# A change to a kernel

A Trainium2 kernel in Tile. Each change is traced through the code before it is run; then its result is given, and at the end why.

## The inputs

From the reference program:

~~~python
D_MODEL = 1024
BATCH = 1
SEQ = 512
DEPTH = 1
CONV_WIDTH = 512
CONV_K = 31
HGRN_HEADS = 4
HGRN_DK = 128
HGRN_DV = 128
HGRN_KW = HGRN_HEADS * HGRN_DK
HGRN_VW = HGRN_HEADS * HGRN_DV
CHUNK = 64
MEM_LEN = 256
XA_HEADS = 4
XA_HEAD_DIM = D_MODEL // XA_HEADS
N_GROUPS = 4
EXPERTS_PER_GROUP = 8
N_EXPERTS = N_GROUPS * EXPERTS_PER_GROUP
TOP_K = 2
D_FF = 512
EPS = 1e-6
ROUTER_BIAS_SCALE = 0.01
_COLS = (CONV_WIDTH, CONV_WIDTH, HGRN_KW, HGRN_KW, HGRN_VW, HGRN_VW, D_MODEL, D_MODEL)
IN_COLS = sum(_COLS)
SPLITS = [sum(_COLS[:i]) for i in range(1, len(_COLS))]
kernel_name = 'hybrid_conv_hgrn2_xattn_hmoe_layer'
_drawn_inputs = setup_inputs
def setup_inputs(seed: int = 0) -> dict:
    key = jax.random.key(seed)
    ks = iter(jax.random.split(key, 32))
    def nrm(shape, fan_in):
        return jax.random.normal(next(ks), shape, jnp.float32) * (fan_in ** -0.5)
    def gain(shape):
        return 1.0 + 0.02 * jax.random.normal(next(ks), shape, jnp.float32)
    def small(shape, scale):
        return scale * jax.random.normal(next(ks), shape, jnp.float32)
    L = DEPTH
    return {
        'x': jax.random.normal(next(ks), (BATCH, SEQ, D_MODEL), jnp.float32),
        'mem': jax.random.normal(next(ks), (BATCH, MEM_LEN, D_MODEL), jnp.float32),
        'norm_mix_g': gain((L, D_MODEL)),
        'w_in': nrm((L, D_MODEL, IN_COLS), D_MODEL),
        'conv_w': nrm((L, CONV_K, CONV_WIDTH), CONV_K),
        'conv_b': small((L, CONV_WIDTH), 0.02),
        'conv_ln_g': gain((L, CONV_WIDTH)),
        'conv_ln_b': small((L, CONV_WIDTH), 0.02),
        'conv_w_out': nrm((L, CONV_WIDTH, D_MODEL), CONV_WIDTH),
        'hgrn_lb_logits': small((L + 1, HGRN_KW), 0.5),
        'hgrn_onorm_g': gain((L, HGRN_DV)),
        'hgrn_w_out': nrm((L, HGRN_VW, D_MODEL), HGRN_VW),
        'w_mix_out': nrm((L, D_MODEL, D_MODEL), D_MODEL),
        'norm_xa_g': gain((L, D_MODEL)),
        'norm_mem_g': gain((L, D_MODEL)),
        'xa_w_q': nrm((L, D_MODEL, D_MODEL), D_MODEL),
        'xa_w_k': nrm((L, D_MODEL, D_MODEL), D_MODEL),
        'xa_w_v': nrm((L, D_MODEL, D_MODEL), D_MODEL),
        'xa_w_o': nrm((L, D_MODEL, D_MODEL), D_MODEL),
        'norm_ffn_g': gain((L, D_MODEL)),
        'router_group_w': nrm((L, D_MODEL, N_GROUPS), D_MODEL),
        'router_group_b': small((L, N_GROUPS), ROUTER_BIAS_SCALE),
        'router_expert_w': nrm((L, D_MODEL, N_EXPERTS), D_MODEL),
        'router_expert_b': small((L, N_EXPERTS), ROUTER_BIAS_SCALE),
        'moe_w_gate': nrm((L, N_EXPERTS, D_MODEL, D_FF), D_MODEL),
        'moe_w_up': nrm((L, N_EXPERTS, D_MODEL, D_FF), D_MODEL),
        'moe_w_down': nrm((L, N_EXPERTS, D_FF, D_MODEL), D_FF),
        'final_norm_g': gain((D_MODEL,)),
    }
def setup_inputs(seed=0):
    import zlib
    import numpy as np
    out = dict(_drawn_inputs(seed))
    spreads = {}
    factors = {'norm_mix_g': 3.029,
     'conv_b': 2.827,
     'conv_ln_g': 12.345,
     'conv_ln_b': 14.28,
     'hgrn_onorm_g': 5.244,
     'norm_xa_g': 8.0,
     'norm_mem_g': 4.897,
     'router_group_b': 44.264,
     'router_expert_b': 38.504,
     'final_norm_g': 9.73,
     'norm_ffn_g': 8.0}
    for name, (base, spread) in spreads.items():
        noise = np.random.default_rng([zlib.crc32(name.encode()), seed]).standard_normal(out[name].shape)
        drawn = base * np.exp(spread * noise) if base else spread * noise
        out[name] = jnp.asarray(drawn.astype(out[name].dtype))
    for name, factor in factors.items():
        out[name] = (out[name] * factor).astype(out[name].dtype)
    return out
~~~

## The kernel

This version passes the check below. Parts that the changes do not touch are left out, as marked.

~~~python
from contextlib import ExitStack
import numpy as np
import concourse.bacc as bacc
import concourse.bass as bass
import concourse.tile as tile
from concourse import bass_utils, mybir
from concourse._compat import with_exitstack
from concourse.bass import ds
F32 = mybir.dt.float32
F32R = mybir.dt.float32r
BF16 = mybir.dt.bfloat16
I32 = mybir.dt.int32
U8 = mybir.dt.uint8
AF = mybir.ActivationFunctionType
OP = mybir.AluOpType
AX = mybir.AxisListType
PSUM = bass.MemoryType.PSUM
SP, ACT, DVE = mybir.EngineType.SP, mybir.EngineType.Activation, mybir.EngineType.DVE
# ... lines 19 to 21 left out
D = 1024
NB = 4
# ... lines 24 to 27 left out
NE = 32
FF = 512
LEVELS = (64, 32, 16, 8, 4, 2, 1)
NST = 4
# ... lines 32 to 53 left out
def pe_cost(out, kw):
    n = free_size(out)
    if kw.get("lhsT") is not None and kw["lhsT"].dtype == F32R:
        return 0.42 * n if n >= 256 else 213
    return 1.68 * n if kw.get("lhsT") is not None else 110
@with_exitstack
def tile_layer(ctx, tc, x, mem, norm_mix_g, w_in, conv_w, conv_b, conv_ln_g, conv_ln_b, conv_w_out,
# ... lines 61 to 67 left out
    V, S, G, PE = meters
# ... lines 69 to 76 left out
    const = ctx.enter_context(tc.tile_pool(name="const", bufs=1))
    keep = ctx.enter_context(tc.tile_pool(name="keep", bufs=1))
    pool = ctx.enter_context(tc.tile_pool(name="pool", bufs=3))
    psum = ctx.enter_context(tc.tile_pool(name="psum", bufs=8, space=PSUM))
    ctx.enter_context(tc.manual_schedule())
    def unit(name, dt=F32):
        return pool.tile([128, 2048], dt, name=name, tag="u", bufs=16)
    def side(name):
        return pool.tile([128, 1024], F32, name=name, tag="x", bufs=2)
    def q4(name, dt=F32, tag="o"):
        return pool.tile([128, 1024], dt, name=name, tag=tag, bufs=4 if tag == "o" else 3)
    def bank(name):
        return psum.tile([128, 512], F32, name=name, tag="b")
    plan = []
    def plan_t(w, c0, ncols, nk):
        for c in range(c0, c0 + ncols, 256):
            for k in range(0, nk, 4):
                plan.append((w, k, 4, c, 256))
    def plan_n(w, c0, ncols):
        for c in range(c0, c0 + ncols, 512):
            for k in range(0, 8, 2):
                plan.append((w, k, 2, c, 512))
    raws, splits, used = [], [], [0]
    RAW, SPL, WIDE = 4, 3, 16
    extra = []
    def push_raw():
        i = len(raws)
        w, k, nk, c, n = plan[i]
        if i < WIDE:
            if i % 2 == 0:
                raws.append(unit("raw2"))
            else:
                raws.append(raws[i - 1])
# ... lines 110 to 115 left out
        raw = pool.tile([128, 1024], F32, name="raw", tag="raw", bufs=2)
        nc.sync.dma_start(out=raw.rearrange("p (k c) -> p k c", k=nk),
                          in_=w[k * 128:(k + nk) * 128, c:c + n].rearrange("(k p) c -> p k c", p=128))
        raws.append(raw)
    def push_split(lo_eng=None):
# ... lines 121 to 124 left out
        hi, lo = q4("wh", F32R, "wh"), q4("wl", F32R, "wl")
        raw = raws[i][:, i % 2 * 1024:][:, :1024] if i < WIDE else raws[i]
        S.copy(out=hi, in_=raw)
        (lo_eng or (V if i < WIDE and i % 2 else G)).tensor_tensor(out=lo, in0=raw, in1=hi.bitcast(F32), op=OP.subtract)
        splits.append(tuple(t.rearrange("p (k c) -> p k c", k=nk) for t in (hi, lo)))
# ... lines 130 to 153 left out
    def step(t):
        try:
            t[1] = next(t[0]) or 0
# ... lines 157 to 160 left out
    def drain(t=None):
        while threads if t is None else t in threads:
            step(t or threads[0])
    def start_thread(gen):
        t = [gen, 0]
        threads.append(t)
# ... lines 167 to 173 left out
        PE.matmul(ps, lhsT=a[0], rhs=b[0], start=start, stop=False)
        PE.matmul(ps, lhsT=a[0], rhs=b[1], start=False, stop=False)
        PE.matmul(ps, lhsT=a[1], rhs=b[0], start=False, stop=stop)
    def gemm_t(ncols, nk, act, n, evac, parts=1, mid=None):
        for c in range(0, ncols, 256):
            pss = [bank("pt") for _ in range(2)]
            ws = []
            for kh in range(nk // 4):
                ws.append(chunk(SPL if parts == 1 else 2))
# ... lines 183 to 205 left out
    def gemm_n(act, blocks, evac, stagger=False, mid=None, after={}):
        pss = [bank("pn") for _ in range(blocks)]
# ... lines 208 to 212 left out
        for j in range(2 if stagger else 4):
            w = chunk()
            for b in range(blocks):
# ... lines 216 to 221 left out
        if stagger:
            ws = [chunk(2), chunk(2)]
            for b in range(blocks):
                for j in range(2):
                    part(2 + j, ws[j], b)
                    if j == 0 and b == blocks - 1:
# ... lines 228 to 231 left out
                if b == blocks - 1:
# ... lines 233 to 248 left out
    xs = keep.tile([128, NB, D], F32, name="xs")
    memx = unit("memx").rearrange("p (b d) -> p b d", b=2)
# ... lines 251 to 254 left out
    for _ in range(2):
        push_raw()
    gmix = q4("gmix")
    extra.append(lambda: nc.sync.dma_start(out=gmix, in_=norm_mix_g.to_broadcast([128, D])))
    for b in range(NB):
        extra.append(lambda b=b: nc.sync.dma_start(out=xs[:, b, :], in_=x[b * 128:(b + 1) * 128, :]))
    extra.append(lambda: done.add("x"))
# ... lines 262 to 268 left out
    tmp = unit("tmp")
# ... lines 270 to 272 left out
    G.memset(tmp[:, 128:384], 0.0)
    ident = const.tile([128, 128], F32, name="ident")
    G.affine_select(ident, ones, pattern=[[1, 128]], compare_op=OP.is_equal, fill=0.0, base=0,
                    channel_multiplier=-1)
    identr = const.tile([128, 128], F32R, name="identr")
    V.tensor_copy(out=identr, in_=ident)
    onesr = const.tile([128, 128], F32R, name="onesr")
    V.tensor_copy(out=onesr, in_=ones)
    st = const.tile([128, 96], F32, name="st")
    def rsqrt_steps(v, y, t):
        V.tensor_scalar(y.bitcast(I32), v.bitcast(I32), 1, None, op0=OP.arith_shift_right)
# ... lines 284 to 286 left out
        for _ in range(3):
# ... lines 288 to 293 left out
    def rsqrt(ssq, y, t, n):
        V.tensor_scalar(ssq, ssq, 1.0 / n, EPS, op0=OP.mult, op1=OP.add)
        for _ in rsqrt_steps(ssq, y, t):
            pass
    def rsqrt_col(v, y, t, p):
        V.tensor_scalar(y.bitcast(I32), v.bitcast(I32), 1, None, op0=OP.arith_shift_right)
# ... lines 300 to 302 left out
        V.scalar_tensor_tensor(t, y, v, y, op0=OP.mult, op1=OP.mult)
# ... lines 304 to 306 left out
        V.tensor_tensor(out=y, in0=y, in1=t, op=OP.mult)
        yield
        V.scalar_tensor_tensor(t, y, v, y, op0=OP.mult, op1=OP.mult)
# ... lines 310 to 312 left out
        V.tensor_scalar(p, p, t, 1.875, op0=OP.mult, op1=OP.add)
        yield
        V.tensor_tensor(out=y, in0=y, in1=p, op=OP.mult)
        yield
    def act_pair(name, dt=F32R):
        hi = [unit(name + "h", dt) for _ in range(2)]
        lo = [unit(name + "l", dt) for _ in range(2)]
# ... lines 320 to 324 left out
        ps = bank("px")
# ... lines 326 to 328 left out
        S.copy(out=dst_h, in_=pv)
        V.tensor_tensor(out=dst_l, in0=pv, in1=dst_h.bitcast(F32), op=OP.subtract)
    memT = [unit("memT", F32R).rearrange("p (k t) -> p k t", k=8) for _ in range(2)]
    gmem = tmp[:, 1152:1160]
    pg = bank("pg")
    PE.transpose(pg[:, :8], grow[:8, :128], ident[:8, :8])
    V.tensor_copy(out=gmem, in_=pg[:, :8])
    sq = [q4("sq") for _ in range(2)]
    for b in range(2):
        S.activation(sq[b], memx[:, b, :], AF.Square, accum_out=st[:, 64 + b:65 + b])
    for k in range(8):
# ... lines 340 to 342 left out
        S.activation(memT[0][:, k, :], pk, AF.Copy, scale=gmem[:, k:k + 1])
# ... lines 344 to 347 left out
    rsqrt(st[:, 64:66], st[:, 66:68], st[:, 68:70], D)
    diag, rmem = (tmp[:, c:c + 256] for c in (1280, 1536))
    for b in range(2):
        V.tensor_scalar(diag[:, b * 128:(b + 1) * 128], ident, st[:, 66 + b:67 + b], None, op0=OP.mult)
# ... lines 352 to 354 left out
    for name, ap, n in (("cb", conv_b[0], 4), ("lng", conv_ln_g[0], 4), ("lnb", conv_ln_b[0], 4),
                        ("lb0", hgrn_lb_logits[0], 4), ("lb1", hgrn_lb_logits[1], 4), ("on", hgrn_onorm_g[0], 1),
                        ("ffn", norm_ffn_g[0], 8)):
        small.append((rows[at:at + n, :], ap.rearrange("(r p) -> r p", p=128)))
        vec_at[name] = at
        at += n
    small.append((trows[:TAPS * 4, :], conv_w.rearrange("t (c p) -> (t c) p", p=128)))
    extra.append(lambda: [nc.sync.dma_start(out=a, in_=b) for a, b in small])
# ... lines 363 to 386 left out
    PCo = const.tile([128, 4, 64], F32, name="PCo")
    tli = const.tile([1, 2 * NTL + 1], I32, name="tli")
    def prepare():
        yield from until("x")
        yield 20000
        for b in range(NB):
            sq = q4("sq")
            S.activation(sq, xs[:, b, :], AF.Square, accum_out=st[:, b:b + 1])
        rsqrt(st[:, 0:4], st[:, 4:8], st[:, 8:12], D)
        yield now() + 2500
        for b in range(NB):
            t = q4("xn")
            V.scalar_tensor_tensor(t, xs[:, b, :], st[:, 4 + b:5 + b], gmix, op0=OP.mult, op1=OP.mult)
            yield now()
            for k2 in range(2):
                sl = slice(b * 128, (b + 1) * 128)
                transposed(t, k2 * 4, hT[0][k2][:, :, sl], hT[1][k2][:, :, sl])
# ... lines 404 to 407 left out
        V.tensor_copy(out=vecs, in_=pv[:, :32])
        V.tensor_scalar(taps, pv[:, 128:128 + TAPS * 4], 0.5, None, op0=OP.mult)
        lbe = tmp[:, 384:400]
        V.tensor_tensor(out=lbe[:, 8:12], in0=vec("lb0", 0, 4), in1=vec("lb1", 0, 4), op=OP.max)
        V.tensor_tensor(out=lbe[:, 0:4], in0=vec("lb0", 0, 4), in1=lbe[:, 8:12], op=OP.subtract)
        V.tensor_tensor(out=lbe[:, 4:8], in0=vec("lb1", 0, 4), in1=lbe[:, 8:12], op=OP.subtract)
        S.activation(lbe[:, 0:8], lbe[:, 0:8], AF.Exp)
        V.tensor_tensor(out=lbe[:, 12:16], in0=lbe[:, 0:4], in1=lbe[:, 4:8], op=OP.add)
# ... lines 416 to 423 left out
        G.iota(prow, pattern=[[1, 128]], base=0, channel_multiplier=0)
        G.iota(pcol, pattern=[[0, 128]], base=0, channel_multiplier=1)
        xr = tmp[:, 768:896].bitcast(I32)
        V.tensor_tensor(out=xr, in0=pcol, in1=prow, op=OP.bitwise_xor)
        V.tensor_tensor(out=trib, in0=prow, in1=pcol, op=OP.is_ge)
        caus, half = tmp[:, 896:1024], tmp[:, 1024:1152]
        V.tensor_tensor(out=caus, in0=prow, in1=pcol, op=OP.is_gt)
        yield
        for li, m in enumerate(LEVELS):
            V.scalar_tensor_tensor(half, xr, float(m), caus, op0=OP.is_ge, op1=OP.mult)
            V.scalar_tensor_tensor(masks[:, li, :], xr, float(2 * m), half, op0=OP.is_lt, op1=OP.mult)
        V.tensor_copy(out=masks[:, 7, :], in_=ident)
        V.memset(reset, 1.0)
        for b in range(NB):
# ... lines 438 to 445 left out
        G.iota(it1, pattern=[[1, 128]], base=1, channel_multiplier=0, allow_small_or_imprecise_dtypes=True)
        G.iota(dn, pattern=[[-1, 4]], base=4, channel_multiplier=0, allow_small_or_imprecise_dtypes=True)
        V.tensor_scalar(dn, dn, BIG, None, op0=OP.mult)
        G.iota(e_row, pattern=[[1, 32]], base=0, channel_multiplier=0, allow_small_or_imprecise_dtypes=True)
        G.iota(e_col, pattern=[[0, 1]], base=0, channel_multiplier=1)
        V.tensor_scalar(base, e_row[:64], -1.0, 32.0, op0=OP.mult, op1=OP.add)
        for e in range(NST):
            V.memset(base[:, e:e + 1], 1e6 * (NST - e))
        V.tensor_scalar(kc[:, 6:7].bitcast(I32), e_col[:64], 31, None, op0=OP.bitwise_and)
        V.tensor_copy(out=kc[:, 0:1], in_=kc[:, 6:7].bitcast(I32))
        V.tensor_scalar(kc[:, 2:3], kc[:, 0:1], -1.0, 32.0, op0=OP.mult, op1=OP.add)
        V.tensor_scalar(kc[:, 3:4], kc[:, 0:1], -1e6, 1e6 * NST, op0=OP.mult, op1=OP.add)
        V.tensor_tensor(out=kc[:, 2:3], in0=kc[:, 2:3], in1=kc[:, 3:4], op=OP.max)
        V.memset(R2, 0.0)
        V.tensor_tensor(out=wr, in0=wr, in1=vec("ffn", 0, 8)[:, :, None].to_broadcast([128, 8, 36]), op=OP.mult)
    keyT = unit("keyT").rearrange("p (k t) -> p k t", k=8)
    valN = unit("valN").rearrange("p (b d) -> p b d", b=2)
    start_thread(prepare())
    first_key = []
    def ev_key(i, ps):
        if i == 0:
            first_key.append(ps)
# ... lines 468 to 473 left out
        V.tensor_tensor(out=keyT[:, i, :], in0=ps, in1=rmem, op=OP.mult)
    def ev_val(b, ps):
        S.activation(valN[:, b, c * 512:(c + 1) * 512], ps, AF.Copy, scale=st[:, 66 + b:67 + b])
# ... lines 477 to 480 left out
    def u4(name, dt=F32):
        return unit(name, dt).rearrange("p (c t) -> p c t", c=4)
    Vn2 = [side("Vn").rearrange("p (b v) -> p b v", b=2) for _ in range(2)]
    Vn = [Vn2[b // 2][:, b % 2, :] for b in range(NB)]
    gemm_n(act_h, NB, lambda b, ps: S.copy(out=Vn[b], in_=ps))
    cum, kT, qT = u4("cum"), u4("kT"), u4("qT")
    def ev_f(i, ps):
        S.activation(cum[:, i, :], ps, AF.Tanh, scale=0.5)
# ... lines 489 to 491 left out
    def ev_silu2(dst, name):
        def ev(i, ps):
            S.activation(dst[:, i, :], ps, AF.Tanh, scale=0.5)
# ... lines 495 to 500 left out
    def hgrn_state():
# ... lines 502 to 504 left out
        ssq, y, t = st[:, 16:32], st[:, 32:48], st[:, 48:64]
        sq = q4("sq")
        for b in range(NB):
            po = bank("po")
            for h in range(NH):
                sl = slice(h * 128, (h + 1) * 128)
                PE.matmul(po[:, sl], lhsT=ST[:, b, sl], rhs=Vn[b][:, sl], start=True, stop=b == 0)
                if b:
                    PE.matmul(po[:, sl], lhsT=qe[:, h, b * 128:(b + 1) * 128], rhs=hs[:, h, :],
                              start=False, stop=True)
            if b < NB - 1:
# ... lines 516 to 522 left out
                for h in range(NH):
                    sl = slice(h * 128, (h + 1) * 128)
                    PE.matmul(pst[:, sl], lhsT=kn[:, sl], rhs=Vn[b][:, sl], start=True, stop=True)
# ... lines 526 to 533 left out
            for h in range(NH):
                S.activation(sq[:, :128], oN[:, b, h * 128:(h + 1) * 128], AF.Square,
                             accum_out=ssq[:, b * 4 + h:b * 4 + h + 1])
            yield now()
        rsqrt(ssq, y, t, 4 * 128)
        V.tensor_scalar(y, y, 0.5, None, op0=OP.mult)
        for b in range(NB):
# ... lines 541 to 546 left out
        for h in range(NH):
            ps = bank("pot")
            for b in range(NB):
                PE.transpose(ps[:, b * 128:(b + 1) * 128], oN[:, b, h * 128:(h + 1) * 128], ident)
            V.scalar_tensor_tensor(gT[:, h, :], ps, vec("on", 0), gT[:, h, :], op0=OP.mult, op1=OP.mult)
            S.activation(ohl[0][:, h, :], gT[:, h, :], AF.Copy, scale=0.5)
# ... lines 553 to 555 left out
    def hgrn_scores():
# ... lines 557 to 563 left out
        G.memset(ST, 0.0)
        def scores(li, left, right, at):
            for b in range(NB):
# ... lines 567 to 584 left out
        for li, m in enumerate(LEVELS):
# ... lines 586 to 592 left out
            if prev is None:
# ... lines 594 to 609 left out
        V.tensor_tensor(out=kevb, in0=cvb[:, :, 127:128].to_broadcast([128, 16, 128]), in1=cvb, op=OP.subtract)
        S.activation(ke, ke, AF.Exp)
        yield from scores(6, prev, prev, at)
        V.tensor_copy(out=elast, in_=qe.rearrange("p c (n t) -> p (c n) t", t=128)[:, :, 127])
        V.tensor_tensor(out=qe, in0=qe, in1=qT, op=OP.mult)
        yield
        V.tensor_tensor(out=ke, in0=ke, in1=kT, op=OP.mult)
# ... lines 617 to 623 left out
        ps = bank(name)
# ... lines 625 to 628 left out
    def conv():
# ... lines 630 to 652 left out
        S.activation(mu, pmu, AF.Copy, scale=1.0 / CW)
        sq = u4("sq")
        for c in range(5):
            if c < 4:
                V.tensor_tensor(out=cv[:, c, :], in0=cv[:, c, :], in1=mu, op=OP.subtract)
                S.activation(sq[:, c, :], cv[:, c, :], AF.Square)
# ... lines 659 to 666 left out
        V.tensor_copy(out=v, in_=pvar)
        yield
        V.tensor_scalar(v, v, 1.0 / CW, EPS, op0=OP.mult, op1=OP.add)
        V.tensor_scalar(y.bitcast(I32), v.bitcast(I32), 1, None, op0=OP.arith_shift_right)
        V.tensor_scalar(y.bitcast(I32), y.bitcast(I32), -1.0, float(0x5F3759DF), op0=OP.mult, op1=OP.add)
        yield
        for _ in range(3):
# ... lines 674 to 690 left out
    for c in range(2):
        def ev_cg(i, ps):
            S.activation(uT[:, 2 * c + i, :], ps, AF.Tanh, scale=0.5)
# ... lines 694 to 704 left out
    def ev_gate(i, ps):
# ... lines 706 to 708 left out
        S.activation(gates[w][i // 4][:, i % 4, :], ps, AF.Tanh, scale=0.5)
# ... lines 710 to 713 left out
        V.scalar_tensor_tensor(t, t, 1.0, ps, op0=OP.add, op1=OP.mult)
# ... lines 715 to 717 left out
    def ev_conv(i, ps):
        t0, t1 = (gates[w][i // 4][:, i % 4, :] for w in range(2))
        V.scalar_tensor_tensor(t0, t0, 1.0, ps, op0=OP.add, op1=OP.mult)
        V.tensor_tensor(out=t0, in0=t0, in1=t1, op=OP.add)
        h, l = (mT[j][i // 4][:, i % 4, :] for j in range(2))
        S.copy(out=h, in_=t0)
        G.tensor_tensor(out=l, in0=t0, in1=h.bitcast(F32), op=OP.subtract)
# ... lines 725 to 727 left out
    h2T = [[unit("h2", F32R).rearrange("p (b k t) -> p b k t", b=4, k=4) for _ in range(2)] for _ in range(2)]
    def resid(b, c, ps, half, col):
        t = xs[:, b, c * 512:(c + 1) * 512]
        V.scalar_tensor_tensor(t, ps, half, t, op0=OP.mult, op1=OP.add)
        sq = q4("sq")
        S.activation(sq[:, :512], t, AF.Square, accum_out=st[:, col + 4 * c + b:col + 4 * c + b + 1])
    xg = [unit("xg").rearrange("p (b d) -> p b d", b=NB) for _ in range(2)]
    def gained(b, c, eng):
        eng.tensor_tensor(out=xg[c][:, b, :], in0=xs[:, b, c * 512:(c + 1) * 512], in1=gxa[:, c * 512:(c + 1) * 512],
# ... lines 737 to 739 left out
    def h2_first():
        for b in range(NB):
            gained(b, 0, G)
        yield now() + 5000
        for b in range(NB):
            h2_piece(b, 0)
            yield now()
    gemm_n(taker(mT), NB, lambda b, ps: resid(b, 0, ps, 0.5, 64))
# ... lines 748 to 754 left out
    def split_kv(h):
        t = unit("kv", F32R).rearrange("p (i two m) -> p i two m", i=4, two=2)
# ... lines 757 to 761 left out
    gemm_n(taker(mT), NB, ev_mix, stagger=True)
    drain()
    dump("x1", xs)
    rq, nrq = st[:, 80:84], st[:, 84:88]
    def rest_of_h2():
        h2_piece(3, 1)
        V.tensor_tensor(out=st[:, 64:68], in0=st[:, 64:68], in1=st[:, 68:72], op=OP.add)
        rsqrt(st[:, 64:68], rq, st[:, 72:76], D)
        V.tensor_scalar(nrq, rq, -1.0 / 16.0, None, op0=OP.mult)
        V.tensor_scalar(rq, rq, 1.0 / 16.0, None, op0=OP.mult)
    mx, sm = st[:, 0:16], st[:, 16:32]
# ... lines 773 to 776 left out
    def scores(h, q2):
        Ps = q4("P").rearrange("p (b m) -> p b m", b=4)
        for b2 in range(2):
# ... lines 780 to 789 left out
            for j in range(2):
                b = b2 * 2 + j
                S.activation(Ps[:, b, :], pv3[:, j, :], AF.Exp, scale=rq[:, b:b + 1],
                             bias=mx[:, a + j:a + j + 1], accum_out=sm[:, a + j:a + j + 1])
        V.reciprocal(sm[:, h * 4:h * 4 + 4], sm[:, h * 4:h * 4 + 4])
        V.tensor_tensor(out=Ps, in0=Ps,
                        in1=sm[:, h * 4:h * 4 + 4, None].to_broadcast([128, 4, 256]), op=OP.mult)
        return Ps
    def probs_t(h, Ps):
        PT[h] = unit("PT", F32R).rearrange("p (i c t) -> p i c t", i=2, c=2)
        for mc in range(2):
            ps = bank("ppt")
            for b in range(NB):
# ... lines 803 to 816 left out
    for h in range(NH):
        q2 = [q4("q2", F32R).rearrange("p (k t) -> p k t", k=2) for _ in range(2)]
# ... lines 819 to 830 left out
        if h > 0:
            pv_out(h - 1)
    eviews = [w.rearrange("e (p k) c -> e p (k c)", k=k) for w, k in ((moe_w_gate, 8), (moe_w_up, 8), (moe_w_down, 4))]
    heavy = [[(NE - 1 - i, 32), (NST + i, 96)] for i in range(HEAVY)]
    mids = [*range(2, NST), *range(NST + HEAVY, NST + HEAVY + MIDS)]
    light = list(range(NST + HEAVY + MIDS, NE - HEAVY))
    triple = [[(mids[i], 64), (light[2 * i], 32), (light[2 * i + 1], 32)] for i in range(len(light) // 2)]
# ... lines 838 to 844 stand in the diff
        res, s0 = [], 0
        for j, (o, cap) in enumerate(blocks[p]):
            off = 0
            while off < cap:
                n = 32 if s0 % 64 or cap - off < 64 else 64
                res.append((s0, n, j, off))
                s0, off = s0 + n, off + n
        return res
    def slots(p):
        return sum(cap for o, cap in blocks[p])
    eidx = [None] * NE
    loaded = {}
    def load_unit(src, i, name):
        u = unit(name)
# ... lines 859 to 862 left out
    def load_halves(src, i, name):
        ts = []
        for h in range(2):
            tag = HALVES[nload[0]][h]
            ts.append(pool.tile([128, 1024], F32, name=name, tag=tag, bufs={"o": 4, "x": 2, "raw": 2}.get(tag, 3)))
# ... lines 868 to 872 left out
            u, kk, n = u[kk // (n // 2)], kk % (n // 2), n // 2
        return u.rearrange("p (k c) -> p k c", k=n)[:, kk, :]
    def expert_src(which, o):
        e = o if o < NST else eidx[o]
        v = eviews[which]
        return v[e] if isinstance(e, int) else v[ds(e, 1)].rearrange("e p c -> p (e c)")
    def loader():
# ... lines 880 to 906 stand in the diff
    plT, pl = bank("plT"), bank("pl")
    rtmp = q4("rtmp")
    rat = [0]
    def rt(*shape):
        n = int(np.prod(shape))
        a = rtmp[:, rat[0]:rat[0] + n]
        rat[0] += n
# ... lines 914 to 919 left out
    def x2_t(b, half):
        ps = bank("px")
        for k in range(4):
            PE.transpose(ps[:, k * 128:(k + 1) * 128], xs[:, b, (half * 4 + k) * 128:(half * 4 + k + 1) * 128], ident)
        return ps
    def half0():
        for b in range(NB):
            ps = x2_t(b, 0)
            V.tensor_copy(out=hb0[:, :, b * 128:(b + 1) * 128], in_=ps.rearrange("p (k t) -> p k t", k=4))
            yield now()
        for k in range(4):
            PE.matmul(plT[:36, :], lhsT=wr[:, k, :], rhs=hb0[:, k, :], start=k == 0, stop=False, skip_group_check=True)
    def turned(b):
        ps = x2_t(b, 1)
        hb1[b] = q4("hb1")
        S.copy(out=hb1[b][:, 0:512], in_=ps)
    def logits(b):
        sl = slice(b * 128, (b + 1) * 128)
        for k in range(4):
            PE.matmul(plT[:36, sl], lhsT=wr[:, 4 + k, :], rhs=hb1[b][:, k * 128:(k + 1) * 128], start=False,
                      stop=k == 3, skip_group_check=True)
        S.copy(out=hb1[b][:36, 512:640], in_=plT[:36, sl])
    def logits_back(b):
        PE.transpose(pl[:, b * 36:(b + 1) * 36], hb1[b][:36, 512:640], ident[:36, :36])
    def factor(b):
        v, y, t, p = (st[:, c + b:c + b + 1] for c in (32, 36, 40, 44))
# ... lines 946 to 958 stand in the diff
    top, quota = rt(4, 8), rt(4)
    PC = rt(4, 64)
    def route(b):
        def col(t):
            return t[:, b:b + 1]
        v0, v1 = top[:, b, 0:1], top[:, b, 1:2]
        V.scalar_tensor_tensor(lg[:, b, :], pl[:, b * 36:(b + 1) * 36], st[:, 36 + b:37 + b], br,
                               op0=OP.mult, op1=OP.add)
        yield
        V.tensor_reduce(out=col(gm), in_=gl[:, b], axis=AX.X, op=OP.max)
# ... lines 969 to 971 left out
        V.tensor_reduce(out=col(kg), in_=gsel[:, b], axis=AX.X, op=OP.max)
# ... lines 973 to 977 left out
        V.max(out=top[:, b], in_=em[:, b])
        yield
        V.tensor_scalar(eq[:, b], em[:, b], v1, None, op0=OP.is_equal)
        V.tensor_scalar(col(quota), v1, v0, 1.0, op0=OP.is_equal, op1=OP.add)
# ... lines 982 to 988 left out
    def go_on(gens, n=99):
        for _ in range(n):
            for g in gens:
                next(g, None)
    def ev_o(b, ps):
        if b == 0:
            V.tensor_scalar(st[:, 32:36], st[:, 32:36], 1.0 / D, EPS, op0=OP.mult, op1=OP.add)
# ... lines 996 to 1002 left out
        if b == 2:
            go_on(ch[0:1], 4)
    def mid_o(b):
        if b == 0:
            drain()
        else:
            turned(b - 1)
# ... lines 1010 to 1018 stand in the diff
            PE.matmul(ppos[:, b * 32:(b + 1) * 32], lhsT=trib if b2 == b else onesb, rhs=Mb[:, b2, :],
                      start=b2 == 0, stop=b2 == b)
        yield
        V.tensor_tensor(out=PC[:, b, 0:32], in0=ppos[:, b * 32:(b + 1) * 32], in1=Mb[:, b], op=OP.mult)
        yield
    OHB = pool.tile([128, 1024], F32, name="OH", tag="raw", bufs=2).rearrange("p (i b s) -> p i b s", i=2, b=4)
    def one_hot(p, pc):
        OH = OHt[p] = OHB[:, p % 2]
        s0 = 0
        for o, n in blocks[p]:
            V.tensor_tensor(out=OH[:, :, s0:s0 + n], in0=it1[:, None, :n].to_broadcast([128, 4, n]),
                            in1=pc[:, :, o:o + 1].to_broadcast([128, 4, n]), op=OP.is_equal)
            s0 += n
        if s0 < 128:
            V.memset(OH[:, :, s0:], 0.0)
    def xt_rows(XT, ps, k):
        V.tensor_tensor(out=XT[:, k:k + 4, :], in0=ps.rearrange("p (k s) -> p k s", k=4),
                        in1=gfn[:, k:k + 4, None].to_broadcast([128, 4, 128]), op=OP.mult)
    def xt_tile():
        return side("XT").rearrange("p (k s) -> p k s", k=8)
    def gather(OH):
        XT = xt_tile()
        for k in range(8):
            if k % 4 == 0:
# ... lines 1043 to 1049 stand in the diff
        return XT
    OHt, XTt = {0: OHB[:, 0]}, {0: xt_tile()}
    g0 = [bank("pd") for _ in range(2)]
    def gather0(b):
        V.tensor_tensor(out=OHt[0][:, b].rearrange("p (j s) -> p j s", j=2),
                        in0=it1[:, None, :64].to_broadcast([128, 2, 64]),
# ... lines 1056 to 1062 stand in the diff
            if k == 3:
                yield
    def chain(b):
        yield from factor(b)
        yield from route(b)
        yield from positions(b)
        yield from gather0(b)
    ch = [chain(b) for b in range(NB)]
    start_thread(half0())
    gemm_n(taker(oT), NB, ev_o, stagger=True, mid=mid_o)
    turned(3)
    logits_back(2)
    go_on(ch[0:3], 2)
    go_on(ch[1:3], 2)
    go_on(ch[0:1], 1)
    go_on(ch[1:2], 1)
    logits(3)
    go_on(ch[2:4], 2)
    go_on(ch[1:4], 2)
# ... lines 1082 to 1098 stand in the diff
            nc.sync.dma_start(out=out[b * 128:(b + 1) * 128, :], in_=xs[:, b, :])
        return
    for b in range(NB):
        PE.matmul(ppos[:, 128:160], lhsT=onesb, rhs=Mb[:, b, :], start=b == 0, stop=b == NB - 1)
    pcnt = bank("pcnt")
    for b in range(NB):
        for j in range(2):
            PE.matmul(pcnt[j * 32:(j + 1) * 32, :1], lhsT=Mb[:, b, :], rhs=onesb[:, :1], start=b == 0, stop=b == NB - 1)
    def order():
# ... lines 1108 to 1111 left out
        V.tensor_scalar(krk, krow, kc[:, 1:2], 0.0, op0=OP.is_gt, op1=OP.add, accum_out=kc[:, 4:5])
        for j in range(2):
            sl = slice(j * 32, (j + 1) * 32)
            V.tensor_scalar(R2[sl, sl], e_row[sl, :], kc[sl, 4:5], None, op0=OP.is_equal)
        V.tensor_copy(out=kc[:, 5:6], in_=pcnt[:64, :1])
    def combine_weights():
        ex, c0 = rt(4), rt(4)
        V.tensor_tensor(out=gex, in0=gl, in1=gm[:, :, None].to_broadcast([128, 4, 4]), op=OP.subtract)
        V.tensor_tensor(out=em, in0=em, in1=top[:, :, 0:1].to_broadcast([128, 4, 32]), op=OP.subtract)
        V.tensor_scalar(em, em, -1000.0, None, op0=OP.max)
        V.tensor_tensor(out=ex, in0=top[:, :, 1], in1=top[:, :, 0], op=OP.subtract)
# ... lines 1123 to 1125 left out
        V.tensor_reduce(out=gs, in_=gex, axis=AX.X, op=OP.add)
        V.scalar_tensor_tensor(c0, ex, 1.0, gs, op0=OP.add, op1=OP.mult)
        V.reciprocal(c0, c0)
        V.tensor_tensor(out=em, in0=em, in1=Mb, op=OP.mult)
        V.tensor_tensor(out=PC[:, :, 32:64], in0=em, in1=c0[:, :, None].to_broadcast([128, 4, 32]), op=OP.mult)
# ... lines 1131 to 1134 left out
        V.tensor_copy(out=ids, in_=pid[0:1, 0:32])
        return pid
    def ordered():
        pct = bank("pct")
        for b in range(NB):
            PE.transpose(pct[:64, b * 128:(b + 1) * 128], PC[:, b, :], ident)
        pcs = q4("pcs")
        S.copy(out=pcs[:64, :512], in_=pct[:64, :])
        ppc = bank("ppc")
        for b in range(NB):
            PE.matmul(ppc[:, b * 64:(b + 1) * 64], lhsT=pcs[:64, b * 128:(b + 1) * 128], rhs=R2, start=True, stop=True)
        V.tensor_copy(out=PCo, in_=ppc[:, :256].rearrange("p (b e) -> p b e", b=4))
    def past_caps(pid):
# ... lines 1148 to 1151 left out
        V.memset(capr[:, NST:NST + HEAVY], 96.0)
        V.memset(capr[:, NST + HEAVY + MIDS:], 32.0)
        V.tensor_tensor(out=crow, in0=pid[0:1, 32:64], in1=capr, op=OP.subtract)
        for i in range(4):
            V.tensor_scalar(nx[:, i, :], crow, float(128 * i), None, op0=OP.is_gt)
        V.tensor_tensor(out=nx[:, 0:2, :], in0=nx[:, 0:2, :], in1=nx[:, 2:4, :], op=OP.add)
        V.tensor_tensor(out=nex, in0=nx[:, 0, :], in1=nx[:, 1, :], op=OP.add)
# ... lines 1159 to 1161 left out
        jt, to, tb, tc_ = (tf[:, i * NTL:(i + 1) * NTL] for i in range(4))
        V.tensor_copy(out=jt, in_=e_row[0:1, :NTL])
        V.tensor_tensor(out=dv, in0=endx[:, None, :].to_broadcast([1, NTL, 32]),
                        in1=jt[:, :, None].to_broadcast([1, NTL, 32]), op=OP.is_le)
        V.tensor_reduce(out=to, in_=dv, axis=AX.X, op=OP.add)
        V.tensor_scalar(to, to, float(NE - 1), None, op0=OP.min)
        V.tensor_tensor(out=dv, in0=dv, in1=nex[:, None, :].to_broadcast([1, NTL, 32]), op=OP.mult)
        V.tensor_reduce(out=tb, in_=dv, axis=AX.X, op=OP.add)
        V.tensor_tensor(out=tb, in0=jt, in1=tb, op=OP.subtract)
        V.tensor_scalar(tb, tb, 128.0, None, op0=OP.mult)
        V.tensor_tensor(out=dv, in0=to[:, :, None].to_broadcast([1, NTL, 32]),
                        in1=e_row[0:1, None, :].to_broadcast([1, NTL, 32]), op=OP.is_equal)
        V.tensor_tensor(out=dv, in0=dv, in1=capr[:, None, :].to_broadcast([1, NTL, 32]), op=OP.mult)
        V.tensor_reduce(out=tc_, in_=dv, axis=AX.X, op=OP.add)
# ... lines 1176 to 1183 stand in the diff
            PE.transpose(ps[:, b * 128:(b + 1) * 128], OH[:, b, :], ident)
# ... lines 1185 to 1205 stand in the diff
        ps = bank("pg")
        for k in range(8):
            for s0, n, j, off in segments(p):
                w = rows_of(ws[j][k // 4], k % 4, 4)
                PE.matmul(ps[s0:s0 + n, :], lhsT=XT[:, k, s0:s0 + n], rhs=w, start=k == 0, stop=k == 7)
            if mid and k == 2:
                mid()
        return ps
    def hidden(sg, hd, n=128):
        ph = bank("ph")
        for k in range(4):
            PE.transpose(ph[:, k * n:(k + 1) * n], sg[:n, k::4], ident[:n, :n])
        S.copy(out=hd[:, :4 * n], in_=ph[:, :4 * n])
    def weighted(pys, wsl, n=128):
        yh, yl = q4("yh", F32R, "wh"), q4("yl", F32R, "wl")
        for hf in range(2):
            sl = slice(hf * 512, (hf + 1) * 512)
            S.activation(yh[:n, sl], pys[hf][:n], AF.Copy, scale=wsl[:n])
            V.scalar_tensor_tensor(yl[:n, sl], pys[hf][:n], wsl[:n], yh[:n, sl].bitcast(F32),
                                   op0=OP.mult, op1=OP.subtract)
        return yh[:n], yl[:n]
    def down(p, hd):
        nw = slots(p)
        ws = loaded[p, 2]
        pys = [bank("py") for _ in range(2)]
        segs = segments(p)
        order = [(k, hf, sg) for k in range(4) for hf in range(2) for sg in segs]
        if p == nblk - 1:
            order = [u for sg in segs for u in order if u[0] < 2 and u[2] == sg] + \
                [u for u in order if u[0] > 1 and u[2] == segs[0]] + [u for u in order if u[0] > 1 and u[2] != segs[0]]
        for k, hf, (s0, n, j, off) in order:
            w = rows_of(ws[j][k // 2], k % 2, 2)[:, hf * 512:(hf + 1) * 512]
            PE.matmul(pys[hf][s0:s0 + n, :], lhsT=hd[:, k * nw + s0:k * nw + s0 + n], rhs=w, start=k == 0, stop=k == 3)
        return weighted(pys, WS[p], nw)
    def combine(oht, y, after=None):
        for b in range(NB):
            for hf in range(2):
                ps = bank("pc")
# ... lines 1244 to 1252 stand in the diff
    def past_block(j):
        oj = nc.values_load(tli[0:1, ds(j, 1)], engines=[SP, DVE], min_val=0, max_val=NE - 1)
        bj = nc.values_load(tli[0:1, ds(j + NTL, 1)], engines=[DVE], min_val=0, max_val=T)
# ... lines 1256 to 1264 stand in the diff
        XT = gather(OH)
# ... lines 1266 to 1274 stand in the diff
            for k in range(8):
                w = ws[which][k // 4].rearrange("p (k c) -> p k c", k=4)[:, k % 4, :]
                PE.matmul(ps, lhsT=XT[:, k, :], rhs=w, start=k == 0, stop=k == 7)
# ... lines 1278 to 1285 stand in the diff
            ps = bank("py")
            for k in range(4):
                w = ws[2][k // 2].rearrange("p (k c) -> p k c", k=2)[:, k % 2, hf * 512:(hf + 1) * 512]
                PE.matmul(ps, lhsT=hd[:, k * 128:(k + 1) * 128], rhs=w, start=k == 0, stop=k == 3)
            pys.append(ps)
        combine(oht, weighted(pys, wsl[:, 0:1]))
    def gain_rows(row):
        gfin = q4("gfin")
        for hf in range(2):
            ps = bank("pgf")
            PE.matmul(ps, lhsT=ident[0:1, 0:1].to_broadcast([1, 128]), rhs=row[:, hf * 512:(hf + 1) * 512],
                      start=True, stop=True)
            S.copy(out=gfin[:, hf * 512:(hf + 1) * 512], in_=ps)
# ... lines 1299 to 1306 stand in the diff
        if p == nblk - 1:
# ... lines 1308 to 1341 stand in the diff
    def norm2(b):
        v, t1, y, t = (st[:, c + b:c + b + 2] for c in (0, 4, 8, 12))
        V.scalar_tensor_tensor(v, t1, 1.0, v, op0=OP.mult, op1=OP.add)
        yield
        V.tensor_scalar(v, v, 1.0 / D, EPS, op0=OP.mult, op1=OP.add)
        yield
        yield from rsqrt_steps(v, y, t)
    fin = [norm2(0), norm2(2)]
# ... lines 1350 to 1356 stand in the diff
            S.activation(rb, rb, AF.Copy, scale=a)
        nc.sync.dma_start(out=out[b * 128:(b + 1) * 128, :], in_=rb)
# ... lines 1359 to 1367 stand in the diff
    go_on(fin[0:1], 5)
    go_on(fin, 12)
    store(0)
    store(1)
    go_on(fin)
    store(2)
    store(3)
# ... lines 1375 to 1378 left out
def kernel(**inputs):
    nc = bacc.Bacc("TRN2", target_bir_lowering=False, num_devices=1)
    arrays, aps = {}, []
    for name in INPUTS:
        a = np.ascontiguousarray(inputs[name])
        arrays[f"in_{name}_dram"] = a
        aps.append(nc.dram_tensor(f"in_{name}_dram", a.shape, mybir.dt.from_np(a.dtype), kind="ExternalInput").ap())
# ... lines 1386 to 1390 left out
~~~

## The check

Each version is built for the chip and then run in the instruction-level simulator with its race detector on. The run must end, and the outputs must be finite and agree with the reference within bounds. A version can fail by a data race, a semaphore race, a deadlock, NaN or inf, wrong values, a read of memory that it has not written, or a refusal by the build. The simulator fills memory that was never written with NaN and refuses most reads of bytes that still belong to an earlier tile. Tile gives a tile its slot at its first write; tiles of one tag take their slots in the order in which the code first writes them, while other ready work may be reordered; a deadlock over slots is found when the kernel is built.

## Change 1, to the kernel above

~~~diff
--- before.py
+++ after.py
@@ -838,7 +838,7 @@
     rest = [(o, 64) for o in mids[len(triple):]]
     rest = [rest[i:i + 2] for i in range(0, len(rest), 2)]
     t, h, r = (iter(v) for v in (triple, heavy, rest[::-1]))
-    blocks = [[(0, 64), (1, 64)]] + [next({"t": t, "h": h, "r": r}[c]) for c in "thtrhtrhtrhrt"]
+    blocks = [[(0, 64), (1, 64)]] + [next({"t": t, "h": h, "r": r}[c]) for c in "tthrhtrhtrhrt"]
     assert sorted(o for blk in blocks for o, cap in blk) == list(range(NE))
     nblk = len(blocks)
     def segments(p):
@@ -880,27 +880,29 @@
         for p, blk in enumerate(blocks):
             for w in range(3):
                 loaded[p, w] = [[] for _ in blk]
-            order = [(w, i, j) for w in range(3) for i in range(2) for j in range(len(blk))]
-            for w, i, j in sorted(order, key=lambda u: p == 1 and blk[u[2]][0] >= NST):
-                o = blk[j][0]
+        for p, blk in enumerate(blocks):
+            order = [(p, w, i, j) for w in range(3) for i in range(2) for j in range(len(blk))]
+            if p == 1:
+                order = order[0::3] + EARLY + order[1::3] + order[2::3]
+            for q, w, i, j in order:
+                if p > 1 and (q, w, i, j) in EARLY:
+                    continue
+                o = blocks[q][j][0]
                 if o >= NST and eidx[o] is None:
                     eidx[o] = nc.values_load(ids[0:1, o:o + 1], engines=[SP], min_val=0, max_val=NE - 1)
                 load = load_halves if nload[0] in HALVES else load_unit
-                loaded[p, w][j].append(load(expert_src(w, o), i, "w" + "gud"[w]))
+                loaded[q, w][j].append(load(expert_src(w, o), i, "w" + "gud"[w]))
                 yield
+    EARLY = [(2, 0, 0, 0), (2, 0, 1, 0)]
     loads, nload, HALVES = loader(), [0], {
-        12: ("wh", "wl"), 15: ("wh", "wl"), 16: ("o", "x"), 17: ("o", "raw")}
+        14: ("wh", "wl"), 17: ("wh", "wl"), 18: ("o", "x"), 19: ("o", "raw")}
     def load_ahead(n):
         while nload[0] < min(n, 6 * NE):
             next(loads)
             nload[0] += 1
-    hn = [unit("hn").rearrange("p (b d) -> p b d", b=2) for _ in range(2)]
     hb0 = unit("hb").rearrange("p (k t) -> p k t", k=4)
-    for t in (*hn, hb0):
-        G.memset(t[:, 0, 0:1], 0.0)
-    def hblk(b):
-        return hn[b // 2][:, b % 2, :]
-    for i in range(2, 10, 2):
+    G.memset(hb0[:, 0, 0:1], 0.0)
+    for i in range(2, 12, 2):
         extra.append(lambda i=i: load_ahead(i))
     gemm_n(taker(oT), NB, lambda b, ps: resid(b, 0, ps, 1.0, 32),
            after={0: lambda: probs_t(3, Ps[3]), 1: lambda: pv_out(3)})
@@ -946,13 +948,6 @@
         V.scalar_tensor_tensor(v, y, 1.0 / D, v, op0=OP.mult, op1=OP.add)
         yield
         yield from rsqrt_col(v, y, t, p)
-    def normed(b, eng):
-        perm = xs[:, b, :].rearrange("p (q k) -> p k q", k=8)
-        h = hblk(b).rearrange("p (k q) -> p k q", k=8)
-        if eng is S:
-            S.activation(h, perm, AF.Copy, scale=st[:, 36 + b:37 + b])
-        else:
-            eng.tensor_scalar(h, perm, st[:, 36 + b:37 + b], None, op0=OP.mult)
     gl, el = lg[:, :, 0:4], lg[:, :, 4:36]
     gm, gs, gsel, gex, kg = rt(4), rt(4), rt(4, 4), rt(4, 4), rt(4)
     em, eq, rank = rt(4, 32), rt(4, 32), rt(4, 32)
@@ -1010,9 +1005,6 @@
         if b > 1:
             logits_back(b - 2)
             go_on(ch[0:1] if b == 2 else ch[1:3], 6)
-        if b == 2:
-            normed(0, S)
-            normed(1, G)
     ppos = bank("ppos")
     def positions(b):
         for b2 in range(b + 1):
@@ -1043,7 +1035,7 @@
                 ps = bank("pd")
             sl = slice(k % 4 * 128, k % 4 * 128 + 128)
             for b in range(NB):
-                PE.matmul(ps[:, sl], lhsT=hblk(b)[:, k * 128:(k + 1) * 128], rhs=OH[:, b, :],
+                PE.matmul(ps[:, sl], lhsT=xs[:, b, k::8], rhs=OH[:, b, :],
                           start=b == 0, stop=b == NB - 1)
             if k % 4 == 3:
                 xt_rows(XT, ps, k - 3)
@@ -1056,7 +1048,7 @@
                         in1=PC[:, b, 0:2, None].to_broadcast([128, 2, 64]), op=OP.is_equal)
         yield
         for k in range(8):
-            PE.matmul(g0[k // 4][:, k % 4 * 128:k % 4 * 128 + 128], lhsT=hblk(b)[:, k * 128:(k + 1) * 128],
+            PE.matmul(g0[k // 4][:, k % 4 * 128:k % 4 * 128 + 128], lhsT=xs[:, b, k::8],
                       rhs=OHt[0][:, b, :], start=b == 0 and k % 4 == 0, stop=b == NB - 1, skip_group_check=True)
             if b == NB - 1 and k % 4 == 3:
                 xt_rows(XTt[0], g0[k // 4], k - 3)
@@ -1082,17 +1074,15 @@
     logits_back(3)
     go_on(ch[0:4], 1)
     go_on(ch[2:4], 4)
-    normed(2, S)
     go_on(ch[2:4], 1)
     go_on(ch[2:3], 1)
     go_on(ch[1:2])
-    normed(3, S)
     go_on(ch[3:4], 3)
     go_on(ch[2:4], 2)
     go_on(ch[2:3], 1)
     go_on(ch[3:4], 6)
     go_on(ch[2:4])
-    load_ahead(18)
+    load_ahead(20)
     dump("x2", xs)
     if upto < 2:
         for b in range(NB):
@@ -1176,8 +1166,11 @@
         V.tensor_tensor(out=tb, in0=tb, in1=tc_, op=OP.add)
         V.tensor_copy(out=tli[:, 0:2 * NTL], in_=tf[:, NTL:3 * NTL])
         V.tensor_copy(out=tli[:, 2 * NTL:], in_=endx[:, NE - 1:NE])
-    acc = xs
-    Y, OHT, WS = {}, {}, {}
+    accs = [unit("acc").rearrange("p (b d) -> p b d", b=2) for _ in range(2)]
+    begun = []
+    Y, OHT, WS, RS = {}, {}, {}, {}
+    def acc(b):
+        return accs[b // 2][:, b % 2, :]
     def turned_oh(OH):
         ps = bank("pst")
         for b in range(NB):
@@ -1185,21 +1178,25 @@
         oht = q4("oht", F32R)[:, :512]
         S.copy(out=oht, in_=ps)
         return oht
-    def sides(p):
+    def slot_cols(p, n):
         OH = OHt[p]
-        OHT[p] = turned_oh(OH)
-        n = len(blocks[p])
         wc = pool.tile([128, 16], F32, name="wc", tag="wc", bufs=2).rearrange("p (b j) -> p b j", b=4)
-        for j, (o, cap) in enumerate(blocks[p]):
+        for j in range(n):
+            o = blocks[p][j][0]
             V.tensor_copy(out=wc[:, :, j:j + 1], in_=PCo[:, :, 32 + o:33 + o])
+        V.tensor_copy(out=wc[:, :, n:n + 1], in_=st[:, 36:40, None])
         pw = bank("pw")
         for s0 in range(0, slots(p), 64):
             for b in range(NB):
-                PE.matmul(pw[s0:s0 + 64, 0:n], lhsT=OH[:, b, s0:s0 + 64], rhs=wc[:, b, 0:n], start=b == 0, stop=b == NB - 1)
+                PE.matmul(pw[s0:s0 + 64, 0:n + 1], lhsT=OH[:, b, s0:s0 + 64], rhs=wc[:, b, 0:n + 1],
+                          start=b == 0, stop=b == NB - 1)
         wsl = pool.tile([128, 8], F32, name="wsl", tag="wsl", bufs=6)
-        for s0, n, j, off in segments(p):
-            V.tensor_copy(out=wsl[s0:s0 + n, 0:1], in_=pw[s0:s0 + n, j:j + 1])
-        WS[p] = wsl[:, 0:1]
+        V.tensor_copy(out=wsl[:, 1:2], in_=pw[:, n:n + 1])
+        RS[p] = wsl[:, 1:2]
+        if n:
+            for s0, m, j, off in segments(p):
+                V.tensor_copy(out=wsl[s0:s0 + m, 0:1], in_=pw[s0:s0 + m, j:j + 1])
+            WS[p] = wsl[:, 0:1]
     def proj(p, which, mid=None):
         ws = loaded[p, which]
         XT = XTt[p]
@@ -1244,9 +1241,10 @@
                 sl = slice(hf * 512, (hf + 1) * 512)
                 for i in range(2):
                     PE.matmul(ps, lhsT=oht[:y[i].shape[0], b * 128:(b + 1) * 128], rhs=y[i][:, sl], start=i == 0, stop=i == 1)
-                V.tensor_tensor(out=acc[:, b, sl], in0=ps, in1=acc[:, b, sl], op=OP.add)
+                V.tensor_tensor(out=acc(b)[:, sl], in0=ps, in1=acc(b)[:, sl] if begun else xs[:, b, sl], op=OP.add)
                 if after:
                     after(b, hf)
+        begun.append(1)
     def past(ntile):
         with tc.For_i(0, ntile, 1) as j:
             past_block(j)
@@ -1256,9 +1254,11 @@
         ej = nc.values_load(ids[0:1, ds(oj, 1)], engines=[SP], min_val=0, max_val=NE - 1)
         it6 = q4("it6", tag="wh")
         G.iota(it6[:, :640], pattern=[[1, 640]], base=1, channel_multiplier=0, allow_small_or_imprecise_dtypes=True)
-        pj = pool.tile([128, 8], F32, name="pj", tag="wsl", bufs=6)
+        pj = pool.tile([128, 16], F32, name="pj", tag="wc", bufs=2)
+        pjw = pj[:, 4:12].rearrange("p (b j) -> p b j", j=2)
         V.tensor_copy(out=pj[:, 0:4, None], in_=PCo[:, :, ds(oj, 1)])
-        V.tensor_copy(out=pj[:, 4:8, None], in_=PCo[:, :, ds(oj + 32, 1)])
+        V.tensor_copy(out=pjw[:, :, 0:1], in_=PCo[:, :, ds(oj + 32, 1)])
+        V.tensor_copy(out=pjw[:, :, 1:2], in_=st[:, 36:40, None])
         OH = pool.tile([128, 1024], F32, name="OH", tag="raw", bufs=2)[:, :512].rearrange("p (b s) -> p b s", b=4)
         V.tensor_tensor(out=OH, in0=it6[:, ds(bj, 128)][:, None, :].to_broadcast([128, 4, 128]),
                         in1=pj[:, 0:4, None].to_broadcast([128, 4, 128]), op=OP.is_equal)
@@ -1266,9 +1266,9 @@
         oht = turned_oh(OH)
         pw = bank("pw")
         for b in range(NB):
-            PE.matmul(pw[:, :1], lhsT=OH[:, b, :], rhs=pj[:, 4 + b:5 + b], start=b == 0, stop=b == NB - 1)
+            PE.matmul(pw[:, :2], lhsT=OH[:, b, :], rhs=pjw[:, b, :], start=b == 0, stop=b == NB - 1)
         wsl = pool.tile([128, 8], F32, name="wsl", tag="wsl", bufs=6)
-        V.tensor_copy(out=wsl[:, 0:1], in_=pw[:, :1])
+        V.tensor_copy(out=wsl[:, 0:2], in_=pw[:, :2])
         ws = [[load_unit(v[ds(ej, 1)].rearrange("e p c -> p (e c)"), i, "w") for i in range(2)] for v in eviews]
         def proj1(which):
             ps = bank("pg")
@@ -1278,8 +1278,8 @@
             return ps
         t = q4("sghd")
         sg, hd = t[:, :512], t[:, 512:]
-        S.activation(sg, proj1(0), AF.Silu)
-        V.tensor_tensor(out=sg, in0=proj1(1), in1=sg, op=OP.mult)
+        S.activation(sg, proj1(0), AF.Silu, scale=wsl[:, 1:2])
+        V.scalar_tensor_tensor(sg, proj1(1), wsl[:, 1:2], sg, op0=OP.mult, op1=OP.mult)
         hidden(sg, hd)
         pys = []
         for hf in range(2):
@@ -1299,8 +1299,9 @@
         return gfin
     def known():
         counts.append(ordered_ids())
+        slot_cols(0, 0)
         combine_weights()
-        load_ahead(36)
+        load_ahead(28)
     counts = []
     order()
     for p in range(nblk):
@@ -1308,34 +1309,41 @@
             grow = q4("grow", tag="wl")[0:1, :]
             nc.scalar.dma_start(out=grow, in_=final_norm_g[None, :])
             ntile = nc.values_load(tli[0:1, 2 * NTL:2 * NTL + 1], min_val=0, max_val=NTL)
-        load_ahead(6 * sum(len(blk) for blk in blocks[:p + 1]) + 16 if p else 18)
+        if p > 1:
+            load_ahead(6 * sum(len(blk) for blk in blocks[:p + 1]) + 16)
         if p and p + 1 < nblk:
             one_hot(p + 1, PCo)
         t = q4("sghd")
         sg, hd = t[:, :512], t[:, 512:]
         n = slots(p)
-        S.activation(sg[:n], proj(p, 0, None if p else known)[:n], AF.Silu)
+        pg = proj(p, 0, None if p else known)
+        S.activation(sg[:n], pg[:n], AF.Silu, scale=RS[p][:n])
         if p:
             combine(OHT[p - 1], Y[p - 1])
+        if p == 1:
+            load_ahead(46)
         if p == nblk - 1:
-            sides(p)
+            OHT[p] = turned_oh(OHt[p])
             gfin = gain_rows(grow)
         pu = proj(p, 1)
-        V.tensor_tensor(out=sg[:n], in0=pu[:n], in1=sg[:n], op=OP.mult)
+        V.scalar_tensor_tensor(sg[:n], pu[:n], RS[p][:n], sg[:n], op0=OP.mult, op1=OP.mult)
         if p:
             if p + 1 < nblk:
                 XTt[p + 1] = gather(OHt[p + 1])
+                slot_cols(p + 1, len(blocks[p + 1]))
             hidden(sg, hd, n)
             if p < nblk - 1:
-                sides(p)
+                OHT[p] = turned_oh(OHt[p])
             Y[p] = down(p, hd)
         else:
             ordered()
             hidden(sg, hd, n)
             one_hot(p + 1, PCo)
-            sides(p)
+            OHT[p] = turned_oh(OHt[p])
+            slot_cols(p, len(blocks[p]))
             Y[p] = down(p, hd)
             XTt[p + 1] = gather(OHt[p + 1])
+            slot_cols(p + 1, len(blocks[p + 1]))
             past_caps(counts[0])
     past(ntile)
     res = [unit("res").rearrange("p (b d) -> p b d", b=2) for _ in range(2)]
@@ -1350,7 +1358,7 @@
     def store(b):
         rb, a = res[b // 2][:, b % 2, :], st[:, 8 + b:9 + b]
         if b == 3:
-            V.scalar_tensor_tensor(rb, acc[:, b, :], a, gfin, op0=OP.mult, op1=OP.mult)
+            V.scalar_tensor_tensor(rb, acc(b), a, gfin, op0=OP.mult, op1=OP.mult)
         elif b == 1:
             V.tensor_scalar(rb, rb, a, None, op0=OP.mult)
         else:
@@ -1359,9 +1367,9 @@
     def last(b, hf):
         sl = slice(hf * 512, (hf + 1) * 512)
         t = q4("sq", tag="wl")
-        S.activation(t[:, :512], acc[:, b, sl], AF.Square, accum_out=st[:, 4 * hf + b:4 * hf + b + 1])
+        S.activation(t[:, :512], acc(b)[:, sl], AF.Square, accum_out=st[:, 4 * hf + b:4 * hf + b + 1])
         if b < 3:
-            G.tensor_tensor(out=res[b // 2][:, b % 2, sl], in0=acc[:, b, sl], in1=gfin[:, sl], op=OP.mult)
+            G.tensor_tensor(out=res[b // 2][:, b % 2, sl], in0=acc(b)[:, sl], in1=gfin[:, sl], op=OP.mult)
         if b * 2 + hf >= 5:
             go_on(fin[0:1], 2 if b == 2 else 1)
     combine(OHT[nblk - 1], Y[nblk - 1], last)
~~~

### Trace

1. Hunks, in order.
- `blocks` pattern: `"tthrhtrhtrhrt"`; block 2 becomes a triple.
- `loader`: `loaded` filled first; `EARLY` moves two gate loads of block 2 forward; `HALVES` keys 14, 17, 18, 19. `hn`, `hblk` removed (two "u" tiles); early `load_ahead` reaches 10.
- `normed` and its four calls removed.
- `gather`, `gather0`: `lhsT=xs[:, b, k::8]`.
- `load_ahead(20)`.
- `accs`: two new "u" tiles, `begun`, `RS`.
- `sides` becomes `slot_cols`: extra column in `wc`, `pw`, `wsl`; new `V.tensor_copy(out=wsl[:, 1:2], in_=pw[:, n:n + 1])`.
- `combine` writes `acc(b)`, first from `xs`.
- `past_block`: `pj` moves to tag "wc", 16 columns; rstd scale.
- `known`: `slot_cols(0, 0)`, `load_ahead(28)`.
- Main loop: new load points, `scale=RS[p][:n]`, `slot_cols(p + 1, ...)`.
- `store`, `last`: `acc(b)`.

2. Block sizes. The assert needs 32 experts. The pattern holds 5 t, 4 h, 4 r as before: 2 + 15 + 8 = 25, so the r blocks hold 7 experts. `light` has 10, so 32 − 4 − 4 − 4 − MIDS = 10 gives MIDS = 10. `mids` has 2 + 10 = 12; 5 go to triples, 7 to `rest`: [2, 2, 2, 1]. `rest[::-1]` hands out the single one first. Triples are 64+32+32 = 128, heavies 32+96 = 128. Positions: p1 t, p2 t, p3 h, p4 r. So block 4 is `[(o, 64)]`, with `slots(4)` = 64.

3. Loader order. Block 0 is loads 0–11. For p = 1, j is fastest with 3 experts, so `order[0::3]` is j = 0 (expert 2, static): loads 12–17. `EARLY` gives 18–19, which is block 2, j = 0, `mids[1]` = 3 < `NST`, also static. `load_ahead(20)` therefore needs no `ids`. Load 20 is the first `values_load`, reached by `load_ahead(28)` after `ordered_ids()`. Appends keep i = 0 before i = 1. At p = 1 `proj(1, 0)` needs gate loads 20, 21 (j = 1) and 26, 27 (j = 2): 28 covers them. `load_ahead(46)` comes before `proj(1, 1)`, and 12 + 18 + 2 + 16 = 48 loads end block 2; p = 2 asks for 64. Is any list short when used? No list is.

4. "u" slots. The up and down units of block 0 are released by `proj(0, 1)` and `down(0)`, which need none of the later loads. `accs` is first written in `combine` at p = 1, after load 27 and before load 28 in code order. Live units then: loads 12, 13, 15, 16, 20–27 make 12; 18 and 19 sit in half tiles; two `accs` bring 14 of 16, and 12, 13, 20, 21, 26, 27 are freed by `proj(1, 0)`. With `accs` live throughout, loads have 14 slots, and the lookahead of 16 waits on SP for releases by earlier PE work. Each block's weights are consumed gate, up, down in load order, so the oldest loads free first. Other tiles still live in "u" and the half tags are partly in left-out lines, so a slot cycle cannot be fully excluded from the printed code.

5. Strided `lhsT=xs[:, b, k::8]`. It is fp32, has 128 columns at step 8, and stays inside the 1024-wide row: last index 7 + 127·8 = 1023. Column q of slice k is feature 8q + k, the same permutation `normed` made and the one `"e (p k) c -> e p (k c)"` expects. `xs` is now read by every gather, and `combine` writes `accs` instead, so `xs` stays x2 until the end. `begun` is empty during the first `combine`, which covers all 4 × 2 pieces; later calls read `acc(b)`. Every `acc` byte is written before it is read.

6. Arithmetic. Silu(rs·g) times (rs·u) equals the old normalised product, since rs is per slot row. `pw[:, n]` = Σ OH·rstd picks the token's rstd; empty slots get 0 and XT is 0 there, so the result is finite. `st[:, 36:40]` is `y` of `factor`; the later writes use columns 0–15.

7. `slot_cols(0, 0)`. `wc[:, :, 0:1]` is written from `st`; `OHt[0]` was fully written by `gather0` for b = 0..3. s0 = 0 and 64 write `pw[0:128, 0:1]`. The two groups start in quadrants 0–1 and 2–3, so their written-bits are separate. The read of `pw[:, 0:1]` is covered. `slot_cols(0, 2)` follows `ordered()`, so `PCo` exists. For a triple, n + 1 = 4 fits the 4 columns of `wc`.

8. `slot_cols` for every block. The writer is `for s0 in range(0, slots(p), 64)` with `PE.matmul(pw[s0:s0 + 64, 0:n + 1], ...)`. The new reader is `V.tensor_copy(out=wsl[:, 1:2], in_=pw[:, n:n + 1])`, all 128 partitions. For p = 1, 2, 3 the slots are 128 and both halves are written. During iteration p = 3 the call is `slot_cols(4, 1)`: `slots(4)` = 64, s0 takes only 0, and only `pw[0:64, 0:2]` is written. The copy reads `pw[0:128, 1:2]`. Does anything write partitions 64–127 of this `pw` tile? Nothing does: `pw = bank("pw")` is fresh, with no memset. The old reader went by `segments(p)`, giving (0, 64), and stayed inside the written range. The slot is one of 8 banks of tag "b", used by many earlier tiles, so those bytes still belong to an earlier tile. Later consumers slice `RS[p][:n]`, but the copy itself is the read that the simulator refuses.

9. Remaining places. `OHB[:, p % 2]`: `one_hot(p + 1)` overwrites the half of block p − 1, whose `turned_oh` was in iteration p − 1; Tile orders that by dependency. "wsl" has 6 slots, with about two live. `pj` has columns 0–11 written, reads stay within them, and `pw[:, :2]` is written on 128 partitions. The removed `normed` calls and memsets wrote only `hn`.

10. Weighing. Shapes, load indices and arithmetic close in steps 3, 5, 6, 7. A slot deadlock at build would come first but is only possible, and step 4 found no cycle in the printed lines. The read in step 8 is certain on every schedule: 64 partitions of `pw` unwritten under that tile at block 4. The forecast is a refused read of another tile's PSUM bytes in `slot_cols(4, 1)`.

Verdict before the run: it reads memory that it has not written, or goes out of bounds (chance of passing: 6 in 100).

### Result

The version read memory that it had not written, or went out of bounds.

~~~text
RuntimeError: Attempt to read data for psum tensor pw_5421 (id: 266) accessed memory that's potentially conflicting with
  - pc_5335 (line 89, id: 258)
~~~

## Trying a fix

Step 8 found this fault: `pw_5421` is the `pw` tile of `slot_cols(4, 1)`, and `pc_5335` is the earlier tile whose bytes the copy of `pw[:, n:n + 1]` reaches beyond `slots(4)` = 64. The repair must bound that copy to the written partitions.

~~~diff
--- before.py
+++ after.py
@@ -1192,5 +1192,5 @@
                           start=b == 0, stop=b == NB - 1)
         wsl = pool.tile([128, 8], F32, name="wsl", tag="wsl", bufs=6)
-        V.tensor_copy(out=wsl[:, 1:2], in_=pw[:, n:n + 1])
+        V.tensor_copy(out=wsl[:slots(p), 1:2], in_=pw[:slots(p), n:n + 1])
         RS[p] = wsl[:, 1:2]
         if n:
~~~

The copy now reads 64 partitions at block 4 and 128 elsewhere, exactly what the loop over `s0` writes. `RS[p]` is only used as `RS[p][:n]` with `n = slots(p)`, so no unwritten scale is read. No tile or slot is added, and the build got past slot allocation. What remains is a fault that the refused read hid, such as one in the rolled loop `past` or in the final stores; steps 5, 6 and 9 argue against one. Chance of passing: 88 in 100.

The patched version passed the check.

The run confirms the bound: the copy now stays on the rows that the `s0` loop writes. The patch cures the refused read, adds no order and gives up nothing of the change. Among the printed readers of a `pw` tile, no other needs it. The pass covers the change's hunks together, so no single one is proven alone, and the patched version was not run on a chip.

## Why change 1 failed

The deciding rule is the check's, stated with it and reported by the message: most reads of bytes that still belong to an earlier tile are refused, this `V.tensor_copy`'s among them. The same matmul loop stands in the original kernel, where the reader went by `segments(p)` and so stayed within the written rows.

The Trainium skill's page "PSUM — Partial Sum Buffer" has bytes that a matmul does not write keep old, readable data. The printed consumers slice `RS[p][:n]` with `n = slots(p)`, so the stale rows would have reached no result.

The trace in hindsight. The forecast was right. Step 8 decided it, using the 64-slot block counted in step 2; both recount correctly.

Step 4 has one false sentence: "Each block's weights are consumed gate, up, down in load order, so the oldest loads free first". Block 1 loads expert by expert, so gate loads 20, 21, 26, 27 free at `proj(1, 0)`, before down load 16, which lasts until `down`.

Step 4 also rested on left-out lines for the other live tiles, and step 2 inferred the left-out MIDS = 10 from the assert. The build succeeded, which settles the slot-deadlock doubt. The patched version's pass settles the strided `lhsT` and the arithmetic for the simulator.

To carry over. When a new copy reads a whole PSUM column whose matmul writers loop up to a per-block size such as `slots(p)`, compute that size for every block and compare the written partitions with the read ones for the smallest block.
